# A change to a kernel

A Trainium2 kernel in raw Bass. Each change is traced through the code before it is run; then its result is given, and at the end why.

## The inputs

From the reference program:

~~~python
D_MODEL = 2048
BATCH = 1
SEQ = 256
DEPTH = 1
GRID_W = 64
N_META = 16
EPS = 1e-6
NEG_INF = -1e30
NA_HEADS = 8
NA_HEAD_DIM = 128
NA_WIN_ROWS = 8
NA_WIN_COLS = 16
NA_COL_BLOCK = 16
NA_KEY_COLS = NA_COL_BLOCK + NA_WIN_COLS
MLA_HEADS = 8
MLA_Q_RANK = 512
MLA_KV_RANK = 256
MLA_NOPE_DIM = 128
MLA_ROPE_DIM = 64
MLA_V_DIM = 128
MLA_QK_DIM = MLA_NOPE_DIM + MLA_ROPE_DIM
ROPE_THETA = 10000.0
Q_BLOCK = 128
D_FF = 5632
CONV_W = 3
NA_WIDTH = NA_HEADS * NA_HEAD_DIM
MLA_WIDTH = MLA_HEADS * MLA_V_DIM
D_MIX = NA_WIDTH + MLA_WIDTH
IN_COLS = 3 * NA_WIDTH + MLA_Q_RANK + MLA_KV_RANK + MLA_ROPE_DIM
IN_SPLITS = [NA_WIDTH, 2 * NA_WIDTH, 3 * NA_WIDTH, 3 * NA_WIDTH + MLA_Q_RANK, 3 * NA_WIDTH + MLA_Q_RANK + MLA_KV_RANK]
CONV_WIDTH = 3
CONV_GROUPS = 8
D_CONV = D_MODEL // 2
HGRN_HEADS = 8
HGRN_DK = 128
HGRN_DV = (D_MODEL // 2) // HGRN_HEADS
D_HGRN_K = HGRN_HEADS * HGRN_DK
D_HGRN_V = HGRN_HEADS * HGRN_DV
CHUNK = 64
N_MOD = 6
D_IN = sum(SPLITS)
def setup_inputs(seed=0):
    out = dict(first_inputs(seed))
    for name, value in second_inputs(seed + 1).items():
        if name != "x":
            out[name + "_2"] = value
    return out
def setup_inputs(seed=0):
    import zlib
    import numpy as np
    out = dict(_drawn_inputs(seed))
    spreads = {}
    factors = {'conv_b': 8.0,
     'b_ada_2': 3.462,
     'norm_mix_g_2': 8.0,
     'lb_param_2': 39.951,
     'gnorm_g_2': 200.0,
     'norm_ffn_g_2': 64.0,
     'norm_final_g_2': 21.337}
    for name, (base, spread) in spreads.items():
        noise = np.random.default_rng([zlib.crc32(name.encode()), seed]).standard_normal(out[name].shape)
        drawn = base * np.exp(spread * noise) if base else spread * noise
        out[name] = __import__('jax').numpy.asarray(drawn.astype(out[name].dtype))
    for name, factor in factors.items():
        out[name] = (out[name] * factor).astype(out[name].dtype)
    return out
~~~

## The kernel

This version passes the check below. Parts that the changes do not touch are left out, as marked.

~~~python
from contextlib import ExitStack
import numpy as np
import concourse.bass as bass
from concourse import mybir
F32 = mybir.dt.float32
F32R = mybir.dt.float32r
ALU = mybir.AluOpType
ACT = mybir.ActivationFunctionType
AX = mybir.AxisListType
P = 128
D = 2048
KD = D // P
META = 16
SEQ = 256
T = META + SEQ
# ... lines 16 to 20 left out
NEG = -1e30
WIN = 16
GRID = 64
# ... lines 24 to 29 stand in the diff
            ("b_ada", 96), ("mix2_g", 16), ("vw0", 8), ("vw1", 8), ("vw2", 8), ("lb0", 8), ("lb1", 8),
            ("gnorm_g", 1), ("ffn2_g", 16), ("fin_g", 16), ("c", 16)]
VEC = {}
# ... lines 33 to 36 left out
CONST_COLS = [("ident", 128), ("ones", 128), ("rot", 64), ("cos", T), ("sin", T), ("namask", 256),
# ... lines 38 to 43 left out
def constants():
# ... lines 45 to 49 left out
    rot = np.zeros((64, 64), np.float32)
# ... lines 51 to 77 left out
NGC = 3
X0, XQ, XKV, XB, XHID, XOC, XOH = "x", "q", "kv", "b", "hid", "oc", "oh"
PAIR = [(0, 128), (128, 128)]
Q0 = META - 2
QT = [(META, P), (META + P, P), (Q0, META - Q0)]
KT = [(META, P), (META + P, P), (0, META)]
class Gemm:
    def __init__(self, operand, t0, t1, tiles, banks):
        self.operand, self.t0, self.t1, self.tiles, self.banks = operand, t0, t1, tiles, banks
# ... lines 87 to 91 left out
    def add(key, w, k0, nk, c0, ncols, operand, t0, t1, tiles=PAIR, banks=None):
# ... lines 93 to 149 left out
SLABS, GEMMS, GEMM_ORDER = make_plan()
def ticks(nk):
# ... lines 152 to 160 stand in the diff
        gen = self.named.get(name)
        if gen in self.slow:
            self.slow.remove(gen)
    def resume(self, name):
        self.slow.append(self.named[name])
    def step(self, queue):
        active = list(queue)
        while active:
            for g in list(active):
                got = next(g, "end")
                if got == "end":
# ... lines 172 to 183 stand in the diff
def pause(n):
    for _ in range(n):
        yield
# ... lines 187 to 198 stand in the diff
NORM_SHIFT = [False, False, False, False, False, False, True, True]
NORM_X = [sum(NORM_CHUNKS[:n]) for n in range(9)]
NORM_HALF = [sum(NORM_CHUNKS[:n]) // 2 for n in range(9)]
NORM_Y = [sum(c // 2 for c, s in zip(NORM_CHUNKS[:n], NORM_SHIFT) if s) for n in range(9)]
N_IN, N_CQ, N_CKV, N_B, N_A, N_FFN1, N_MIX2, N_FFN2 = range(8)
PAIR_BASE = {N_IN: 0, N_CQ: 8, N_CKV: 10}
SQ_COUNT = {N_B: 8, N_A: 8, N_FFN1: 16, N_MIX2: 16, N_FFN2: 16, 8: 16}
SQ_ORDER = [N_B, N_A, N_FFN1, N_MIX2, N_FFN2, 8]
# ... lines 207 to 212 left out
def build(nc, A, out):
    ctx = ExitStack()
    with ctx:
# ... lines 216 to 218 left out
        def at(name, shape, dt, offset):
            size = 4 * int(np.prod(shape[1:]))
            assert offset + size <= limit, (name, offset, size, limit)
            return nc.alloc_sbuf_tensor_at(name, shape, dt, offset=offset), offset + size
        def sb(name, shape, dt=F32):
            t, cursor[0] = at(name, shape, dt, cursor[0])
            cursor[0] = (cursor[0] + 31) // 32 * 32
            return t
        def sem(name):
            return ctx.enter_context(nc.semaphore(name))
# ... lines 229 to 233 left out
        H = sb("H", [P, KD, T])
# ... lines 235 to 239 left out
        small = sb("small", [P, 256])
# ... lines 241 to 243 left out
        ada_off = cursor[0]
# ... lines 245 to 250 left out
        ps = [ctx.enter_context(nc.psum_tensor(f"ps{i}", [P, 512], F32)) for i in range(8)]
        PX = ps[4:8]
        first = [at(f"first{i}", [P, T], F32, arena + 4 * T * i)[0] for i in range(10)]
# ... lines 254 to 257 left out
        shared = cursor[0]
        cq = sb("cq", [P, 4, T])
# ... lines 260 to 268 stand in the diff
        keep, cursor[0] = cursor[0], ada_off
        na_sets[0] = [[sb(f"na0{n}{j}", [P, T]) for n in "qkv"] for j in range(2)]
        cursor[0] = keep
# ... lines 272 to 280 stand in the diff
        h2, off = at("h2", [P, 8, T], F32, off)
        assert off <= mla_end
# ... lines 283 to 312 left out
        def C(name, n, rows=P):
            return cst[0:rows, CST[name]:CST[name] + n]
# ... lines 315 to 357 left out
        s_h = [sem(f"h_landed{i}") for i in range(4)]
        s_vec, s_cst = sem("vec_landed"), sem("cst_landed")
        s_raw = [sem(f"raw_landed{i}") for i in range(NR)]
        s_hi, s_lo, s_slab = sem("slab_hi_split"), sem("slab_lo_split"), sem("slab_multiplied")
        s_part = sem("first_head_multiplied")
        s_bank = [sem(f"bank_read{b}") for b in range(4)]
        s_pa, s_pm, s_pd, s_pp = (sem(f"pair_{n}") for n in ("act_squared", "dve_squared", "added", "summed"))
        s_rs, s_rr = sem("root_taken"), sem("rstd_ready")
        s_nx, s_nh, s_ny = sem("norm_scaled"), sem("norm_hi"), sem("norm_shifted")
        s_nlv, s_nlp = sem("norm_lo_dve"), sem("norm_lo_pool")
        s_one, s_kp2, s_gq = sem("one_set"), sem("kpe_squared"), sem("gains_ready")
        s_krp, s_kr = sem("kpe_rotated"), sem("kpe_steps")
# ... lines 370 to 375 stand in the diff
        s_spread = sem("spread_written")
        s_sq = {"a": sem("square_taken"), "b": sem("square_taken_b")}
        s_sp = {"a": sem("square_added"), "b": sem("square_added_b")}
        s_ss = sem("squares_summed")
        s_h2 = [sem(f"residual_landed{i}") for i in range(2)]
        s_ada = [sem(f"ada_landed{i}") for i in range(NADA)]
        s_cact, s_acc, s_apm, s_mod, s_gain = (sem(n) for n in ("c_activated", "ada_added", "ada_transposed", "mod_ready", "gain_ready"))
        s_asum = sem("ada_summed")
        s_bd, s_be = sem("bound_steps"), sem("bound_exps")
        s_gca, s_gcd, s_silu = sem("conv_begun"), sem("conv_left"), sem("gate_activated")
        s_hidh, s_hidl = sem("hidden_hi"), sem("hidden_lo")
        s_mkl, s_mkp = sem("masks_landed"), sem("masks_ready")
        s_sig, s_hf = sem("hgrn_sigmoid"), sem("hgrn_forget")
        s_hpe, s_hact, s_hdve = sem("hgrn_pe"), sem("hgrn_act"), sem("hgrn_dve")
        s_ohh, s_ohl, s_och, s_ocl = (sem(n) for n in ("hgrn_out_hi", "hgrn_out_lo", "conv_out_hi", "conv_out_lo"))
        s_cy, s_cv = sem("taps_begun"), sem("taps_added")
        s_mg, s_mgh, s_mgl = sem("merged_ready"), sem("merged_hi"), sem("merged_lo")
        s_fp, s_fa, s_fd, s_out = sem("final_pool"), sem("final_act"), sem("final_dve"), sem("out_written")
        ROW = 7 * 31
# ... lines 395 to 399 left out
        def keys_na(j):
            return T if j < 2 else META
        def key_tiles(nk):
            return [t for t in range(3) if KT[t][0] < nk]
        def sync_program(sp):
            hT = A["hT"].rearrange("(c p) t -> p c t", p=P)
            for i in range(4):
                sp.dma_start(H[:, 4 * i:4 * i + 4, :], hT[:, 4 * i:4 * i + 4, :]).then_inc(s_h[i], 16)
            bias_at = {done(("na", p, 2)) + 2: p for p in range(4)}
            bias_n = [0, 0]
            def load_bias(p):
                rpb, mb = spread, A["na_meta_bias"]
                for j in range(2):
                    head = 2 * p + j
# ... lines 414 to 420 stand in the diff
                        dst = na_bias[j][64 * (r % 2):64 * (r % 2) + 64, r // 2, META:T].rearrange("p (a b) -> p a b", a=4)
                        sp.dma_start(dst, src).then_inc(s_bias[j], 16)
                    for t in range(2):
                        src = bass.AP(tensor=mb.tensor, offset=mb.offset + head * META, ap=[[0, P], [1, META]])
                        sp.dma_start(na_bias[j][:, t, 0:META], src).then_inc(s_bias[j], 16)
            sp.wait_ge(s_h[1], 16)
            for i, (w, kw, _, n, c0, ncols) in enumerate(SLABS):
                if i in bias_at:
                    load_bias(bias_at[i])
                if i == done((1, "down", 1, 7)) + 3:
                    sp.wait_ge(s_slab, done((1, "down", 1, 7)))
                    sp.dma_start(masks32[:, :], A["masks"]).then_inc(s_mkl, 16)
                if i >= NR:
                    sp.wait_ge(s_lo, 2 * (i - NR) + 2)
                view = A[w].rearrange("(c p) n -> p c n", p=P)[:, kw:kw + n, c0:c0 + ncols]
                sp.dma_start(raw[i % NR][:, 0:n * ncols].rearrange("p (c n) -> p c n", c=n), view).then_inc(s_raw[i % NR], 16)
            oT = out.rearrange("(c p) t -> p c t", p=P)
            for q in range(4):
                sp.wait_ge(s_fd, 3 * (q + 1))
# ... lines 440 to 442 left out
        def tensor_program(pe):
            lanes = Lanes()
            ada_done = [0]
            def gemm(key, ready=None, hold=False):
                g = GEMMS[key]
                x = OPERAND[g.operand]
                n = g.t1 - g.t0
                for j, b in enumerate(g.banks):
                    if g.use[j] > 1:
                        pe.wait_ge(s_bank[b], g.use[j] - 1)
                for i in g.slabs:
                    _, _, k0, nk, _, ncols = SLABS[i]
                    last = i == g.slabs[-1]
                    h = wh[i % NS][:, 0:nk * ncols].rearrange("p (c n) -> p c n", c=nk)
                    l = wl[i % NS][:, 0:nk * ncols].rearrange("p (c n) -> p c n", c=nk)
                    for c in range(nk):
                        k = k0 + c
                        if c == 0:
                            pe.wait_ge(s_lo, 2 * i + 1)
                        if c == nk // 2:
                            pe.wait_ge(s_lo, 2 * i + 2)
                        if ready is not None:
                            ready(k)
                        end = last and c == nk - 1
                        for j, (o, w) in enumerate(g.tiles):
                            dst = ps[g.banks[j]][0:w, 0:n]
                            pe.matmul(dst, h[:, c, o:o + w], x[:, 0, k, g.t0:g.t1], start=(k == 0), stop=False)
                            pe.matmul(dst, h[:, c, o:o + w], x[:, 1, k, g.t0:g.t1], start=False, stop=False)
                            m = pe.matmul(dst, l[:, c, o:o + w], x[:, 0, k, g.t0:g.t1], start=False, stop=end)
                            if c == nk - 1 and j == len(g.tiles) - 1:
                                m.then_inc(s_slab, 1)
                        if c in ticks(nk) and not (hold and last):
                            lanes.pump(c == nk - 1 or c == nk // 2 - 1)
            def gemm_by_head(key, ready=None):
                g = GEMMS[key]
                x = OPERAND[g.operand]
                (i,) = g.slabs
                _, _, _, nk, _, ncols = SLABS[i]
                h = wh[i % NS][:, 0:nk * ncols].rearrange("p (c n) -> p c n", c=nk)
                l = wl[i % NS][:, 0:nk * ncols].rearrange("p (c n) -> p c n", c=nk)
                for head in range(2):
                    for j in (2 * head, 2 * head + 1):
                        pe.wait_ge(s_bank[g.banks[j]], g.use[j] - 1)
                    for c in range(nk):
                        if head == 0 and c == 0:
                            pe.wait_ge(s_lo, 2 * i + 1)
                        if head == 0 and c == nk // 2:
                            pe.wait_ge(s_lo, 2 * i + 2)
                        if head == 0 and ready is not None:
                            ready(c)
                        for j in (2 * head, 2 * head + 1):
                            o, w = g.tiles[j]
                            dst = ps[g.banks[j]][0:w, 0:g.t1 - g.t0]
                            pe.matmul(dst, h[:, c, o:o + w], x[:, 0, c, g.t0:g.t1], start=(c == 0), stop=False)
                            pe.matmul(dst, h[:, c, o:o + w], x[:, 1, c, g.t0:g.t1], start=False, stop=False)
                            m = pe.matmul(dst, l[:, c, o:o + w], x[:, 0, c, g.t0:g.t1], start=False, stop=(c == nk - 1))
                        if c == nk - 1:
                            m.then_inc((s_part, s_slab)[head], 1)
                        if head == 1 and c in ticks(nk):
                            lanes.pump(c == nk - 1 or c == nk // 2 - 1)
            def normed(n):
                def ready(k):
                    if k % 2:
                        pe.wait_ge(s_nlp, NORM_HALF[n] + k // 2 + 1)
                    else:
                        pe.wait_ge(s_nlv, NORM_HALF[n] + k // 2 + 1)
                return ready
# ... lines 510 to 518 left out
            def square_sums(n):
                m = T - (NORM_T0[n] if n < 8 else 16)
                who = "b" if n == N_B else "a"
                count, bufs, bank = SQ_COUNT[n], sq_bufs(n), PX[2]
# ... lines 523 to 564 left out
            def mod_until(g):
                while ada_done[0] < g:
                    lanes.pump()
            def rstds(lane):
                bank, k2, q2 = PX[lane], lane_r[lane], lane_p[lane]
                pe.matmul(bank[:, 0:T], ones, k2[:, :], start=True, stop=True)
                for j, (t, _) in enumerate(QT):
# ... lines 572 to 578 stand in the diff
                yield MORE
                yield from pause(PAUSES[0])
                def scores(j):
                    o, w = QT[j]
                    for i, (l, r) in enumerate(qk):
                        m = pe.matmul(bank[0:w, 0:keys_of(j)], l[:, o:o + w], r[:, 0:keys_of(j)], start=(i == 0), stop=(i == len(qk) - 1))
# ... lines 585 to 590 stand in the diff
                    for _ in range(5):
                        yield MORE
                    yield from pause(PAUSES[1] if j < 2 else PAUSES[2])
                    pe.wait_ge(s_ldve[lane], event(DVE_EV, f"nm{j}", n))
                    for t in key_tiles(nk):
                        ko, kn = KT[t]
                        m = pe.transpose(bank[0:kn, P * t:P * t + w], pb[0:w, ko:ko + kn], ident[0:w, 0:w])
                    m.then_inc(s_lpe[lane], 1)
# ... lines 599 to 612 stand in the diff
                lane, n = 2 + j, p
                q, qr, k, kr, v = mla_q[j], mla_qr[j], mla_k[j], mla_kr[j], mla_v[j]
                yield from pause(PAUSES[4])
                pe.wait_ge(s_lpool[j], 2 * n + 2)
                rstds(lane)
                yield MORE
                yield MORE
                yield MORE
# ... lines 621 to 627 stand in the diff
            def na(j, p):
                lane, n = j, p
                q, k, v = sets_of(2 * p + j, j)
                yield from pause(PAUSES[4])
                if n == 0:
                    pe.wait_ge(s_kr, 4)
                pe.wait_ge(s_lact[lane], event(NA_ACT, "a3", n))
# ... lines 635 to 639 left out
                pe.wait_ge(s_lact[lane], event(NA_ACT, "sq", n))
# ... lines 641 to 643 left out
            x_in = normed(N_IN)
# ... lines 645 to 650 left out
            for o in ORDER:
                p = int(o[1])
# ... lines 653 to 660 stand in the diff
                        lanes.start("fin_b", finish(N_B, "mla0", "mla1"))
                    continue
                n = "qkv".index(o[0])
                gemm(("na", p, n))
                if o[0] == "v":
                    lanes.drain("na0", "na1")
                    lanes.start("na1", na(1, p), front=True)
                    lanes.start("na0", na(0, p), front=True)
            lanes.start("fin_a", finish(N_A, "na0", "na1"))
            lanes.drain("fin_b")
# ... lines 671 to 673 left out
            lanes.drain("fin_a")
# ... lines 675 to 690 left out
            def hgrn(p):
# ... lines 692 to 706 left out
                for lv in range(8):
                    bank = (bA, bB)[lv % 2]
# ... lines 709 to 780 left out
        def gpsimd_program(pool):
            lanes = Lanes()
            ada_done = [0]
            def gemm(key, hold=False):
                for i in GEMMS[key].slabs:
                    nk = SLABS[i][3]
                    last = i == GEMMS[key].slabs[-1]
                    for c in sorted(ticks(nk)):
                        if not (hold and last):
                            lanes.pump(c == nk - 1 or c == nk // 2 - 1)
# ... lines 791 to 803 left out
            def squares(n, i):
                who = "b" if n == N_B else "a"
                count, bufs = SQ_COUNT[n], sq_bufs(n)
                m = T - (NORM_T0[n] if n < 8 else 16)
                if 1 <= i < count - 2:
                    pool.wait_ge(s_sq[who], SQ_ACT[n] + i + 1)
                    if i > 1:
                        pool.wait_ge(s_sp[who], SQ_POOL[n] + i - 1)
                    acc = sq_acc(n)[:, 0:m]
                    pool.tensor_tensor(acc, acc, bufs[(i - 1) % len(bufs)][:, 0:m], ALU.add).then_inc(s_sp[who], 1)
# ... lines 814 to 825 left out
            def attend():
                yield MORE
                yield from pause(PAUSES[0])
                for j in range(3):
                    for _ in range(5):
                        yield MORE
                    yield from pause(PAUSES[1] if j < 2 else PAUSES[2])
                    yield MORE
                    yield from pause(PAUSES[3])
                    yield MORE
                    yield MORE
# ... lines 837 to 850 left out
            def na(j, p):
                pool.wait_ge(s_bias[j], 96 * (p + 1))
                pool.tensor_tensor(na_bias[j][:, :, META:T], na_bias[j][:, :, META:T],
                                   C("namask", 256).unsqueeze(1).to_broadcast([P, 2, 256]), ALU.add).then_inc(s_nab[j], 1)
# ... lines 855 to 857 left out
                yield from pause(PAUSES[5])
                yield from attend()
                squares(N_A, 2 * p + j)
            def ada():
                w = A["w_ada_2"].rearrange("(c p) n -> p c n", p=P)
                def fetch(i):
                    g, k = divmod(i, 16)
                    if i >= NADA:
# ... lines 866 to 872 stand in the diff
                for i in range(24 * 16):
                    g, k = divmod(i, 16)
# ... lines 875 to 880 left out
            def mod_until(g):
                while ada_done[0] < g:
                    lanes.pump()
            pool.memset(small[:, 251:252], 1.0).then_inc(s_one, 1)
            for h in range(HEADS):
                src = bass.AP(tensor=A["na_rpb"].tensor, offset=A["na_rpb"].offset + h * 465 + 4 * 31, ap=[[0, GRID], [1, ROW]])
                pool.dma_start(spread[h].rearrange("(a b) -> a b", a=GRID), src).then_inc(s_spread, 16)
# ... lines 888 to 891 left out
            pool.wait_ge(s_cst, 16)
            for o in ORDER:
                p = int(o[1])
# ... lines 895 to 902 stand in the diff
                        lanes.start("fin_b", finish(N_B, "mla0", "mla1"))
                    continue
                gemm(("na", p, "qkv".index(o[0])))
                if o[0] == "v":
                    lanes.drain("na0", "na1")
                    lanes.start("na1", na(1, p), front=True)
                    lanes.start("na0", na(0, p), front=True)
            lanes.start("fin_a", finish(N_A, "na0", "na1"))
# ... lines 911 to 917 stand in the diff
            pool.dma_start(H[:, 8:16, :], hT[:, 8:16, :]).then_inc(s_h2[1], 16)
            lanes.start("ada", ada(), slow=True)
            for g in range(8):
                gemm(("outb", g))
            lanes.drain("fin_a")
            for g in range(8):
                gemm(("outa", g), hold=(g == 7))
                for j in range(2):
                    squares(N_FFN1, 2 * g + j)
# ... lines 927 to 976 left out
        def scalar_program(act):
            lanes = Lanes()
            halves = [0]
            def split(upto):
                while halves[0] < min(upto, 2 * len(SLABS)):
                    i, h = divmod(halves[0], 2)
                    nk, ncols = SLABS[i][3], SLABS[i][5]
                    part = slice((0, nk // 2)[h] * ncols, (nk // 2, nk)[h] * ncols)
# ... lines 985 to 990 left out
            def gemm(key, hold=False):
                for i in GEMMS[key].slabs:
                    nk = SLABS[i][3]
                    held = hold and i == GEMMS[key].slabs[-1]
                    split(2 * (i + 1) if held else 2 * (i + 2) + 1)
                    for c in range(nk):
                        if held:
                            continue
                        if c in ticks(nk):
                            lanes.pump(c == nk - 1 or c == nk // 2 - 1)
                        if c == nk // 2 - 1:
                            split(2 * (i + 3))
# ... lines 1003 to 1052 left out
            def squares(n, i, src, source_sem, value):
                who = "b" if n == N_B else "a"
                count, bufs = SQ_COUNT[n], sq_bufs(n)
                m = T - (NORM_T0[n] if n < 8 else 16)
                act.wait_ge(source_sem, value)
                if i == 0:
                    act.activation(sq_acc(n)[:, 0:m], src, ACT.Square).then_inc(s_sq[who], 1)
                else:
                    if i > len(bufs):
                        act.wait_ge(s_sp[who], SQ_POOL[n] + i - len(bufs))
                    act.activation(bufs[(i - 1) % len(bufs)][:, 0:m], src, ACT.Square).then_inc(s_sq[who], 1)
# ... lines 1064 to 1080 left out
            def evac(key, j, w, dst, part=0):
                if part:
                    act.wait_ge(s_part, part)
                else:
                    act.wait_ge(s_slab, done(key))
# ... lines 1086 to 1092 stand in the diff
                act.activation(vt[:, 0:2, :], bank[:, 0:256].rearrange("p (a b) -> p a b", a=2), ACT.Copy)
                act.activation(vt[0:META, 2, :], bank[0:META, 256:384], ACT.Copy).then_inc(s_lact[lane], 1)
                yield from pause(PAUSES[0])
                for j, (o, w) in enumerate(QT):
                    nk = keys_of(j)
                    yield MORE
                    yield MORE
                    yield MORE
                    src, p_, sc = bank[0:w, 0:nk], pb[0:w, 0:nk], rq[0:w, j:j + 1]
                    if DVE_EV is NA_DVE:
                        src, sc = p_, 1.0
                    act.wait_ge(s_ldve[lane], event(DVE_EV, f"mx{j}", n))
                    act.activation(p_, src, ACT.Exp, bias=cc[0:w, 0:1], scale=sc, accum_out=cc[0:w, 1:2]).then_inc(s_lact[lane], 1)
                    yield MORE
                    yield MORE
                    yield from pause(PAUSES[1] if j < 2 else PAUSES[2])
# ... lines 1109 to 1120 stand in the diff
                yield MORE
                act.wait_ge(s_lpe[lane], event(PE_EV, "rs", n))
                act.activation(r[:, :], bank[:, 0:T], ACT.Sqrt, bias=eps, scale=1.0 / size).then_inc(s_lact[lane], 1)
                act.activation(rq, bank[:, 400:403], ACT.Sqrt, bias=eps, scale=1.0 / size).then_inc(s_lact[lane], 1)
                yield MORE
# ... lines 1126 to 1132 stand in the diff
                yield from pause(PAUSES[4])
                yield from rstds(lane, MLA_PE, n, 192)
# ... lines 1135 to 1142 stand in the diff
                if n == 0:
                    act.wait_ge(s_kr, 4)
                act.wait_ge(*last_use(("na", p, 0), j))
                act.activation(lane_p[lane][:, Q0:T], q[:, Q0:T], ACT.Square).then_inc(s_lact[lane], 1)
                act.wait_ge(*last_use(("na", p, 1), j))
                act.activation(lane_r[lane][:, :], k[:, :], ACT.Square).then_inc(s_lact[lane], 1)
                yield from pause(PAUSES[4])
# ... lines 1150 to 1157 stand in the diff
            ready_sqrt()
            pair_squares(N_IN)
# ... lines 1160 to 1163 left out
            for g in range(2):
                gemm(("cq", g))
                for j in range(2):
                    evac(("cq", g), j, P, cq[:, 2 * g + j, Q0:T])
            gemm(("ckv", 0))
            for j in range(2):
                evac(("ckv", 0), j, P, ckv[:, j, :])
            gemm(("kpe", 0))
            evac(("kpe", 0), 0, 64, kpe[:, :])
# ... lines 1173 to 1177 left out
            for o in ORDER:
                p = int(o[1])
# ... lines 1180 to 1197 stand in the diff
                        lanes.start("fin_b", finish(N_B, done(("kvup", 3)), "mla0", "mla1"))
                    continue
                n = "qkv".index(o[0])
                gemm(("na", p, n))
                for j in range(2):
                    evac(("na", p, n), j, P, na_sets[p % 2][j][n][:, GEMMS[("na", p, n)].t0:T])
                if o[0] == "v":
                    lanes.drain("na0", "na1")
# ... lines 1206 to 1208 left out
            lanes.drain("fin_b")
# ... lines 1210 to 1215 left out
            lanes.drain("fin_a")
# ... lines 1217 to 1221 left out
            def ffn(b):
                gc_use = 2 * HALF * (b - 1)
                for f in range(2):
                    for g in range(HALF // 2):
# ... lines 1226 to 1235 left out
                        for j in range(2):
                            u = first_use + j
                            gc, src = gct[u % NGC], ps[j]
# ... lines 1239 to 1296 left out
            for p in range(4):
                for n in "qfig":
# ... lines 1299 to 1303 left out
                    for j in range(2):
                        src, dst = ps[GEMMS[key].banks[j]][:, 0:SEQ], set_of(p)[n][:, j, :]
# ... lines 1306 to 1378 left out
        def vector_program(dve):
# ... lines 1380 to 1382 left out
            def split(upto):
                while halves[0] < min(upto, 2 * len(SLABS)):
                    i, h = divmod(halves[0], 2)
                    nk, ncols = SLABS[i][3], SLABS[i][5]
                    part = slice((0, nk // 2)[h] * ncols, (nk // 2, nk)[h] * ncols)
# ... lines 1388 to 1390 left out
            def gemm(key, hold=False):
                for i in GEMMS[key].slabs:
                    nk = SLABS[i][3]
                    held = hold and i == GEMMS[key].slabs[-1]
                    split(2 * (i + 1) if held else 2 * (i + 2) + 1)
                    for c in range(nk):
                        if held:
                            continue
                        if c in ticks(nk):
                            lanes.pump(c == nk - 1 or c == nk // 2 - 1)
                        if c == nk // 2 - 1:
                            split(2 * (i + 3))
# ... lines 1403 to 1477 left out
            def key_rope():
# ... lines 1479 to 1482 left out
                dve.tensor_tensor(lane_r[1][0:64, 0:T], PX[1][0:64, 0:T], sin, ALU.mult).then_inc(s_kr, 1)
                dve.tensor_tensor(kpe[:, :], kpe[:, :], cos, ALU.mult).then_inc(s_kr, 1)
                dve.wait_ge(s_kr, 3)
                dve.tensor_tensor(kpe[:, :], kpe[:, :], lane_r[1][0:64, 0:T], ALU.add).then_inc(s_kr, 1)
            def attend(lane, PE_EV, ACT_EV, DVE_EV, n, bias, keys_of):
                bank, pb, cc = PX[lane], lane_p[lane], lane_c[lane]
                rq = cc[:, 4:7]
                yield MORE
                yield from pause(PAUSES[0])
                for j, (o, w) in enumerate(QT):
                    nk = keys_of(j)
# ... lines 1494 to 1501 stand in the diff
                        dve.wait_ge(s_ldve[lane], event(DVE_EV, f"mr{j}", n))
                        dve.tensor_reduce(cc[0:w, 0:1], p_, AX.X, ALU.max, negate=True).then_inc(s_ldve[lane], 1)
                    else:
                        dve.tensor_reduce(cc[0:w, 3:4], src, AX.X, ALU.max, negate=True).then_inc(s_ldve[lane], 1)
                        yield MORE
                        dve.wait_ge(s_ldve[lane], event(DVE_EV, f"mr{j}", n))
                        dve.tensor_tensor(cc[0:w, 0:1], cc[0:w, 3:4], sc, ALU.mult).then_inc(s_ldve[lane], 1)
                    yield MORE
                    yield MORE
                    dve.wait_ge(s_lact[lane], event(ACT_EV, f"ex{j}", n))
                    dve.reciprocal(cc[0:w, 2:3], cc[0:w, 1:2]).then_inc(s_ldve[lane], 1)
                    yield MORE
                    dve.wait_ge(s_ldve[lane], event(DVE_EV, f"rc{j}", n))
                    dve.tensor_scalar(p_, p_, cc[0:w, 2:3], None, ALU.mult).then_inc(s_ldve[lane], 1)
# ... lines 1516 to 1520 left out
            def rstds(lane, ACT_EV, n):
                r, rq = lane_r[lane], lane_c[lane][:, 4:7]
                yield MORE
                yield MORE
                dve.wait_ge(s_lact[lane], event(ACT_EV, "sk", n))
                dve.reciprocal(r[:, :], r[:, :]).then_inc(s_ldve[lane], 1)
                dve.wait_ge(s_lact[lane], event(ACT_EV, "sq", n))
                dve.reciprocal(rq, rq).then_inc(s_ldve[lane], 1)
                yield MORE
            def mla(j, p):
# ... lines 1531 to 1537 stand in the diff
                dve.wait_ge(s_ldve[lane], event(MLA_DVE, "rq", n))
                dve.scalar_tensor_tensor(out=k[:, :], in0=k[:, :], scalar=gq[:, 4:5], in1=r[:, :], op0=ALU.mult, op1=ALU.mult).then_inc(s_ldve[lane], 1)
                dve.tensor_tensor(kr[:, :], kpe[:, :], r[0:64, :], ALU.mult).then_inc(s_ldve[lane], 1)
                yield from pause(PAUSES[5])
                dve.wait_ge(s_lpe[lane], event(MLA_PE, "rope", n))
                dve.tensor_tensor(sqa[0:64, Q0:T], PX[lane][0:64, 0:T - Q0], sin[:, Q0:T], ALU.mult).then_inc(s_ldve[lane], 1)
                dve.tensor_tensor(qr, qr, cos[:, Q0:T], ALU.mult).then_inc(s_ldve[lane], 1)
                dve.wait_ge(s_ldve[lane], event(MLA_DVE, "rc", n))
                dve.tensor_tensor(qr, qr, sqa[0:64, Q0:T], ALU.add).then_inc(s_ldve[lane], 1)
                yield from pause(PAUSES[6])
# ... lines 1548 to 1587 left out
            def gain_of(k, name, groups):
                dst = one_sc[:, 16 * k:16 * k + 16]
# ... lines 1590 to 1594 left out
            def residual(key, j, c, t0, scale=None, old=None):
                s, use = last_use(key, j)
                new = ps[GEMMS[key].banks[j]][:, 0:T - t0]
                dst = H[:, c, t0:T]
# ... lines 1599 to 1619 left out
            for o in ORDER:
                p = int(o[1])
                if o[0] == "m":
# ... lines 1623 to 1631 stand in the diff
                        lanes.start("fin_b", finish(N_B, "mla0", "mla1"))
                    continue
                gemm(("na", p, "qkv".index(o[0])))
                if o[0] == "v":
                    lanes.drain("na0", "na1")
                    lanes.start("na1", na(1, p), front=True)
                    lanes.start("na0", na(0, p), front=True)
            lanes.start("fin_a", finish(N_A, "na0", "na1"))
            lanes.drain("fin_b")
# ... lines 1641 to 1678 left out
            def ffn(b):
                gc_use = 2 * HALF * (b - 1)
                for f in range(2):
                    for g in range(HALF // 2):
# ... lines 1683 to 1685 left out
                        if b == 1:
                            for j in range(2):
                                u = first_use + j
                                n = HALF * f + 2 * g + j
                                gc, src = gct[u % NGC], ps[j]
# ... lines 1691 to 1730 left out
            def hgrn(p):
# ... lines 1732 to 1754 left out
                for lv in range(8):
                    bank = (bA, bB)[lv % 2]
# ... lines 1757 to 1802 left out
            for p in range(4):
                for n in "qfig":
                    key = (n, p)
                    gemm(key)
                    for j in range(2):
                        d, src, c = set_of(p)[n][:, j, :], ps[GEMMS[key].banks[j]][:, 0:SEQ], 2 * p + j
# ... lines 1809 to 1943 left out
~~~

## The check

Each version is built for the chip and then run in the instruction-level simulator with its race detector on. The run must end, and the outputs must be finite and agree with the reference within bounds. A version can fail by a data race, a semaphore race, a deadlock, NaN or inf, wrong values, a read of memory that it has not written, or a refusal by the build. The simulator fills memory that was never written with NaN and refuses most reads of bytes that still belong to an earlier tile.

## Change 1, to the kernel above

~~~diff
--- before.py
+++ after.py
@@ -24,6 +24,7 @@
 SLAB = 2048
 ORDER = "q0 m0 k0 v0 q1 m1 k1 v1 m2 q2 k2 v2 m3 q3 k3 v3".split()
 PAUSES = [1, 3, 2, 1, 2, 3, 2]
+LAST_SCORES = PAUSES[4] + PAUSES[5] + PAUSES[6] + PAUSES[0] + 2 * (PAUSES[1] + PAUSES[3]) + 1
 LEVELS = [1, 2, 4, 8, 16, 32, 64]
 VEC_ROWS = [("mix_g", 16), ("na_q_g", 1), ("na_k_g", 1), ("cq_g", 4), ("ckv_g", 2), ("mq_g", 2), ("mk_g", 2),
             ("na_out_g", 8), ("mla_out_g", 8), ("ffn_g", 16), ("cw0", 44), ("cw1", 44), ("cw2", 44), ("cb", 44),
@@ -152,9 +153,10 @@
     return {c for c in range(nk) if (c + 1) * 4 % nk == 0 or c == nk - 1}
 class Lanes:
     def __init__(self):
-        self.slow, self.quick, self.named = [], [], {}
+        self.slow, self.quick, self.named, self.pumps = [], [], {}, {}
     def start(self, name, gen, slow=False, front=False):
         self.named[name] = gen
+        self.pumps[gen] = 0
         queue = self.slow if slow else self.quick
         queue.insert(0 if front else len(queue), gen)
     def stop(self, name):
@@ -172,12 +174,16 @@
                     queue.remove(g)
                 if got != MORE:
                     active.remove(g)
+                    self.pumps[g] += 1
     def pump(self, everything=True):
         if everything:
             self.step(self.slow)
         self.step(self.quick)
     def running(self, *names):
         return any(self.named.get(n) in self.slow or self.named.get(n) in self.quick for n in names if n in self.named)
+    def reach(self, pumps, *names):
+        while any(self.running(n) and self.pumps[self.named[n]] < pumps for n in names):
+            self.pump()
     def drain(self, *names):
         while self.running(*names):
             self.pump()
@@ -187,12 +193,12 @@
 def emit(gen):
     for _ in gen:
         pass
-MLA_ACT = ["a1", "a2", "a3", "sk", "sq", "vt", "ex0", "pt0", "out0", "ex1", "pt1", "out1", "ex2", "pt2", "out2"]
+MLA_ACT = ["a1", "a2", "a3", "sk", "sq", "vt", "ex0", "pt0", "ex1", "pt1", "ex2", "pt2", "out"]
 MLA_DVE = ["n2", "rk", "rq", "n3", "n4", "ra", "rc", "rt", "mr0", "mx0", "rc0", "nm0", "mr1", "mx1", "rc1", "nm1", "mr2", "mx2", "rc2", "nm2"]
-MLA_PE = ["rs", "rope", "vt", "s0", "pt0", "s1", "pt1", "s2", "pt2", "pv2"]
-NA_ACT = ["a1", "a3", "sk", "sq", "vt", "ex0", "pt0", "out0", "ex1", "pt1", "out1", "ex2", "pt2", "out2"]
+MLA_PE = ["rs", "rope", "vt", "s0", "pt0", "s1", "pt1", "s2", "pt2", "pv"]
+NA_ACT = ["a1", "a3", "sk", "sq", "vt", "ex0", "pt0", "ex1", "pt1", "ex2", "pt2", "out"]
 NA_DVE = ["rk", "rq", "n3", "mr0", "mx0", "rc0", "nm0", "mr1", "mx1", "rc1", "nm1", "mr2", "mx2", "rc2", "nm2"]
-NA_PE = ["rs", "vt", "s0", "pt0", "s1", "pt1", "s2", "pt2", "pv2"]
+NA_PE = ["rs", "vt", "s0", "pt0", "s1", "pt1", "s2", "pt2", "pv"]
 def event(names, name, n):
     return n * len(names) + names.index(name) + 1
 NORM_CHUNKS = [16, 4, 2, 8, 8, 16, 16, 16]
@@ -260,9 +266,9 @@
         ckv = sb("ckv", [P, 2, T])
         cursor[0] = shared
         mla_q = [sb(f"mla_q{i}", [P, T]) for i in range(2)]
-        mla_qr = [sb(f"mla_qr{i}", [64, T]) for i in range(2)]
+        mla_qr = [sb(f"mla_qr{i}", [P, T]) for i in range(2)]
         mla_k = [sb(f"mla_k{i}", [P, T]) for i in range(2)]
-        mla_kr = [sb(f"mla_kr{i}", [64, T]) for i in range(2)]
+        mla_kr = [sb(f"mla_kr{i}", [P, T]) for i in range(2)]
         mla_v = [sb(f"mla_v{i}", [P, T]) for i in range(2)]
         mla_end = cursor[0]
         na_sets = [None, [[sb(f"na1{n}{j}", [P, T]) for n in "qkv"] for j in range(2)]]
@@ -272,9 +278,10 @@
         na_bias = [sb(f"na_bias{j}", [P, 2, T]) for j in range(2)]
         lane_vt = [sb(f"vt{j}", [P, 3, P]) for j in range(4)]
         lane_p = [sb(f"lp{j}", [P, T]) for j in range(4)]
-        lane_pt = [sb(f"lpt{j}", [P, 3, P]) for j in range(4)]
+        arena_pt = sb("lpt", [P, 3, 2, T - Q0])
+        lane_pt = [arena_pt[:, 0], arena_pt[:, 1], at("lpt2", [P, 2, T - Q0], F32, ada_off + 6 * T * 4)[0], arena_pt[:, 2]]
         lane_r = [sb(f"lr{j}", [P, T]) for j in range(4)]
-        lane_c = [sb(f"lc{j}", [P, 8]) for j in range(4)]
+        lane_c = [small[:, 128 + 8 * j:136 + 8 * j] for j in range(4)]
         out_a, _ = at("out_a", [P, 8, T], F32, hoff)
         out_b, _ = at("out_b", [P, 8, T], F32, hoff + 8 * T * 4)
         xb, off = at("xb", [P, 2, 8, T], F32R, arena)
@@ -370,6 +377,7 @@
         s_lpe = [sem(f"lane_pe{i}") for i in range(4)]
         s_lact = [sem(f"lane_act{i}") for i in range(4)]
         s_ldve = [sem(f"lane_dve{i}") for i in range(4)]
+        s_pad = sem("rotary_padded")
         s_lpool = [sem(f"lane_squares_added{j}") for j in range(2)]
         s_nab = [sem(f"bias_masked{j}") for j in range(2)]
         s_bias = [sem(f"bias_landed{j}") for j in range(2)]
@@ -414,7 +422,7 @@
                     if p == 0:
                         sp.wait_ge(s_spread, 16 * HEADS)
                     else:
-                        sp.wait_ge(s_lact[j], event(NA_ACT, "out2", p - 1))
+                        sp.wait_ge(s_lact[j], event(NA_ACT, "out", p - 1))
                     for r in range(4):
                         src = bass.AP(tensor=rpb.tensor, offset=rpb.offset + head * GRID * ROW + (3 - r) * 31 + 15,
                                       ap=[[ROW - 1, GRID], [31, 4], [1, GRID]])
@@ -572,7 +580,7 @@
                     m = pe.matmul(bank[:, 400 + j:401 + j], q2[:, t:t + P], ones[:, 0:1], start=True, stop=True)
                 m.then_inc(s_lpe[lane], 1)
             def attend(lane, ACT_EV, DVE_EV, n, v, qk, keys_of):
-                bank, pb, ptb, vt = PX[lane], lane_p[lane], lane_pt[lane], lane_vt[lane]
+                bank, pb, ptb, pt2, vt = PX[lane], lane_p[lane], lane_pt[lane], lane_r[lane], lane_vt[lane]
                 for j, (o, w) in enumerate(KT):
                     m = pe.transpose(bank[0:w, P * j:P * j + P], v[:, o:o + w], ident)
                 m.then_inc(s_lpe[lane], 1)
@@ -585,6 +593,8 @@
                     m.then_inc(s_lpe[lane], 1)
                 pe.wait_ge(s_lact[lane], event(ACT_EV, "vt", n))
                 pe.wait_ge(s_ldve[lane], event(DVE_EV, "rt" if DVE_EV is MLA_DVE else "n3", n))
+                if DVE_EV is MLA_DVE and n == 0:
+                    pe.wait_ge(s_pad, 4)
                 scores(0)
                 for j, (o, w) in enumerate(QT):
                     nk = keys_of(j)
@@ -599,14 +609,13 @@
                     yield MORE
                     yield from pause(PAUSES[3])
                     pe.wait_ge(s_lact[lane], event(ACT_EV, f"pt{j}", n))
-                    tiles = key_tiles(nk)
-                    for i, t in enumerate(tiles):
-                        kn = KT[t][1]
-                        m = pe.matmul(bank[:, 384:384 + w], vt[0:kn, t, :], ptb[0:kn, t, 0:w], start=(i == 0), stop=(i == len(tiles) - 1))
                     if j < 2:
                         scores(j + 1)
                     else:
-                        m.then_inc(s_lpe[lane], 1)
+                        c = 0 if nk == T else META - Q0
+                        pe.matmul(bank[:, 0:T - Q0], vt[0:META, 2, :], pt2[0:META, 0:T - Q0], start=True, stop=False)
+                        pe.matmul(bank[:, c:T - Q0], vt[:, 0, :], ptb[:, 0, c:T - Q0], start=False, stop=False)
+                        pe.matmul(bank[:, c:T - Q0], vt[:, 1, :], ptb[:, 1, c:T - Q0], start=False, stop=True).then_inc(s_lpe[lane], 1)
                     yield MORE
                     yield MORE
             def mla(j, p):
@@ -621,7 +630,7 @@
                 yield from pause(PAUSES[5])
                 pe.wait_ge(s_ldve[lane], event(MLA_DVE, "n2", n))
                 pe.wait_ge(s_lact[lane], event(MLA_ACT, "sq", n))
-                pe.matmul(PX[lane][0:64, 0:T - Q0], C("rot", 64, 64), qr[:, Q0:T], start=True, stop=True).then_inc(s_lpe[lane], 1)
+                pe.matmul(PX[lane][0:64, 0:T - Q0], C("rot", 64, 64), qr[0:64, Q0:T], start=True, stop=True).then_inc(s_lpe[lane], 1)
                 yield from pause(PAUSES[6])
                 pe.wait_ge(s_ldve[lane], event(MLA_DVE, "ra", n))
                 yield from attend(lane, MLA_ACT, MLA_DVE, n, v, [(q, k), (qr, kr)], lambda j: T)
@@ -653,8 +662,9 @@
                 if o[0] == "m":
                     lanes.drain("latent", "key_rope")
                     gemm_by_head(("qup", p), normed(N_CQ) if p == 0 else None)
+                    lanes.reach(LAST_SCORES, "mla0", "mla1")
+                    gemm_by_head(("kvup", p), normed(N_CKV) if p == 0 else None)
                     lanes.drain("mla0", "mla1")
-                    gemm_by_head(("kvup", p), normed(N_CKV) if p == 0 else None)
                     lanes.start("mla1", mla(1, p), front=True)
                     lanes.start("mla0", mla(0, p), front=True)
                     if p == 3:
@@ -866,7 +876,7 @@
                         pool.wait_ge(s_acc, i - NADA + 1)
                     pool.dma_start(ada_raw[i % NADA][:, :], w[:, k, 512 * g:512 * g + 512]).then_inc(s_ada[i % NADA], 16)
                 for lane in range(4):
-                    pool.wait_ge(s_lact[lane], event(NA_ACT, "out2", 2) if lane < 2 else event(MLA_ACT, "out2", 3))
+                    pool.wait_ge(s_lact[lane], event(NA_ACT, "out", 2) if lane < 2 else event(MLA_ACT, "out", 3))
                 for i in range(AHEAD):
                     fetch(i)
                 yield
@@ -895,8 +905,9 @@
                 if o[0] == "m":
                     lanes.drain("latent")
                     gemm(("qup", p))
+                    lanes.reach(LAST_SCORES, "mla0", "mla1")
+                    gemm(("kvup", p))
                     lanes.drain("mla0", "mla1")
-                    gemm(("kvup", p))
                     lanes.start("mla1", mla(1, p), front=True)
                     lanes.start("mla0", mla(0, p), front=True)
                     if p == 3:
@@ -911,7 +922,7 @@
             lanes.drain("fin_b")
             hT = A["hT"].rearrange("(c p) t -> p c t", p=P)
             for lane in (2, 3):
-                pool.wait_ge(s_lact[lane], event(MLA_ACT, "out2", 3))
+                pool.wait_ge(s_lact[lane], event(MLA_ACT, "out", 3))
             pool.dma_start(h2[:, :, :], hT[:, 0:8, :]).then_inc(s_h2[0], 16)
             pool.wait_ge(s_nlv, NORM_HALF[N_B + 1])
             pool.wait_ge(s_nlp, NORM_HALF[N_B + 1])
@@ -1086,7 +1097,7 @@
                 s, use = last_use(key, j)
                 act.activation(dst, ps[GEMMS[key].banks[j]][0:w, 0:GEMMS[key].t1 - GEMMS[key].t0], ACT.Copy).then_inc(s, 1)
             def attend(lane, PE_EV, DVE_EV, n, dst, keys_of):
-                bank, pb, ptb, vt, cc = PX[lane], lane_p[lane], lane_pt[lane], lane_vt[lane], lane_c[lane]
+                bank, pb, ptb, pt2, vt, cc = PX[lane], lane_p[lane], lane_pt[lane], lane_r[lane], lane_vt[lane], lane_c[lane]
                 rq = cc[:, 4:7]
                 yield MORE
                 act.wait_ge(s_lpe[lane], event(PE_EV, "vt", n))
@@ -1109,12 +1120,13 @@
                     yield MORE
                     act.wait_ge(s_lpe[lane], event(PE_EV, f"pt{j}", n))
                     if len(key_tiles(nk)) == 3:
-                        act.activation(ptb[:, 0:2, 0:w], bank[:, 0:256].rearrange("p (a b) -> p a b", a=2)[:, :, 0:w], ACT.Copy)
-                    act.activation(ptb[0:META, 2, 0:w], bank[0:META, 256:256 + w], ACT.Copy).then_inc(s_lact[lane], 1)
+                        act.activation(ptb[:, :, o - Q0:o - Q0 + w], bank[:, 0:256].rearrange("p (a b) -> p a b", a=2)[:, :, 0:w], ACT.Copy)
+                    act.activation(pt2[0:META, o - Q0:o - Q0 + w], bank[0:META, 256:256 + w], ACT.Copy).then_inc(s_lact[lane], 1)
                     yield from pause(PAUSES[3])
                     yield MORE
-                    act.wait_ge(s_lpe[lane], event(PE_EV, f"s{j + 1}" if j < 2 else "pv2", n))
-                    act.activation(dst[:, o:o + w], bank[:, 384:384 + w], ACT.Copy).then_inc(s_lact[lane], 1)
+                    if j == 2:
+                        act.wait_ge(s_lpe[lane], event(PE_EV, "pv", n))
+                        act.activation(dst, bank[:, 0:T - Q0], ACT.Copy).then_inc(s_lact[lane], 1)
                     yield MORE
             def rstds(lane, PE_EV, n, size):
                 bank, r, rq = PX[lane], lane_r[lane], lane_c[lane][:, 4:7]
@@ -1126,7 +1138,7 @@
             def mla(j, p):
                 lane, n, head = 2 + j, p, 2 * p + j
                 sqa, sqb = lane_p[lane], lane_pt[lane][0:64, :, :].rearrange("p a b -> p (a b)")[:, 0:T]
-                for dst, src, key, b in ((sqa[:, Q0:T], mla_q[j][:, Q0:T], "qup", 2 * j), (sqb[:, Q0:T], mla_qr[j][:, Q0:T], "qup", 2 * j + 1),
+                for dst, src, key, b in ((sqa[:, Q0:T], mla_q[j][:, Q0:T], "qup", 2 * j), (sqb[:, Q0:T], mla_qr[j][0:64, Q0:T], "qup", 2 * j + 1),
                                          (lane_r[lane][:, :], mla_k[j][:, :], "kvup", 2 * j)):
                     act.wait_ge(*last_use((key, p), b))
                     act.activation(dst, src, ACT.Square).then_inc(s_lact[lane], 1)
@@ -1135,8 +1147,8 @@
                 yield MORE
                 yield from pause(PAUSES[5])
                 yield from pause(PAUSES[6])
-                yield from attend(lane, MLA_PE, MLA_DVE, n, out_b[:, head, :], lambda j: T)
-                squares(N_B, head, out_b[:, head, Q0:T], s_lact[lane], event(MLA_ACT, "out2", n))
+                yield from attend(lane, MLA_PE, MLA_DVE, n, out_b[:, head, Q0:T], lambda j: T)
+                squares(N_B, head, out_b[:, head, Q0:T], s_lact[lane], event(MLA_ACT, "out", n))
             def na(j, p):
                 lane, n, head = j, p, 2 * p + j
                 q, k, v = sets_of(head, j)
@@ -1150,8 +1162,8 @@
                 yield from rstds(lane, NA_PE, n, 128)
                 yield MORE
                 yield from pause(PAUSES[5])
-                yield from attend(lane, NA_PE, NA_DVE, n, out_a[:, head, :], keys_na)
-                squares(N_A, head, out_a[:, head, Q0:T], s_lact[lane], event(NA_ACT, "out2", n))
+                yield from attend(lane, NA_PE, NA_DVE, n, out_a[:, head, Q0:T], keys_na)
+                squares(N_A, head, out_a[:, head, Q0:T], s_lact[lane], event(NA_ACT, "out", n))
             act.dma_start(vec[:, :], A["vecs"]).then_inc(s_vec, 16)
             act.dma_start(cst[:, :], A["consts"]).then_inc(s_cst, 16)
             act.wait_ge(s_one, 1)
@@ -1180,18 +1192,21 @@
                 if o[0] == "m":
                     lanes.drain("latent")
                     gemm(("qup", p))
-                    lanes.drain("mla0", "mla1")
+                    lanes.reach(LAST_SCORES, "mla0", "mla1")
                     if p == 0:
                         act.wait_ge(s_nx, NORM_X[N_CKV + 1])
                     for j in range(2):
+                        if p:
+                            act.wait_ge(s_lpe[2 + j], event(MLA_PE, "s2", p - 1))
                         part = 0 if j else 2 * p + 1
                         evac(("qup", p), 2 * j, P, mla_q[j][:, Q0:T], part)
-                        evac(("qup", p), 2 * j + 1, 64, mla_qr[j][:, Q0:T], part)
+                        evac(("qup", p), 2 * j + 1, 64, mla_qr[j][0:64, Q0:T], part)
                     gemm(("kvup", p))
                     for j in range(2):
                         part = 0 if j else 2 * p + 2
                         evac(("kvup", p), 2 * j, P, mla_k[j][:, :], part)
                         evac(("kvup", p), 2 * j + 1, P, mla_v[j][:, :], part)
+                    lanes.drain("mla0", "mla1")
                     lanes.start("mla1", mla(1, p), front=True)
                     lanes.start("mla0", mla(0, p), front=True)
                     if p == 3:
@@ -1494,8 +1509,6 @@
                     yield MORE
                     src, p_, sc = bank[0:w, 0:nk], pb[0:w, 0:nk], rq[0:w, j:j + 1]
                     dve.wait_ge(s_lpe[lane], event(PE_EV, f"s{j}", n))
-                    if j:
-                        dve.wait_ge(s_lact[lane], event(ACT_EV, f"out{j - 1}", n))
                     if bias is not None:
                         dve.scalar_tensor_tensor(out=p_, in0=src, scalar=sc, in1=bias(j), op0=ALU.mult, op1=ALU.add).then_inc(s_ldve[lane], 1)
                         yield MORE
@@ -1531,7 +1544,7 @@
                 lane, n = 2 + j, p
                 qr, k, kr, r, sqa = mla_qr[j], mla_k[j], mla_kr[j], lane_r[lane], lane_p[lane]
                 dve.wait_ge(s_lact[lane], event(MLA_ACT, "a2", n))
-                qr = qr[:, Q0:T]
+                qr, kr = qr[0:64, Q0:T], kr[0:64, :]
                 dve.tensor_scalar(qr, qr, gq[0:64, 1:2], None, ALU.mult).then_inc(s_ldve[lane], 1)
                 yield from pause(PAUSES[4])
                 yield from rstds(lane, MLA_ACT, n)
@@ -1623,9 +1636,13 @@
                     lanes.drain("latent", "key_rope")
                     if p == 0:
                         dve.wait_ge(s_kr, 4)
+                        dve.wait_ge(s_nx, NORM_X[N_CKV + 1])
+                        for x in mla_qr + mla_kr:
+                            dve.memset(x[64:P, :], 0.0).then_inc(s_pad, 1)
                     gemm(("qup", p))
+                    lanes.reach(LAST_SCORES, "mla0", "mla1")
+                    gemm(("kvup", p))
                     lanes.drain("mla0", "mla1")
-                    gemm(("kvup", p))
                     lanes.start("mla1", mla(1, p), front=True)
                     lanes.start("mla0", mla(0, p), front=True)
                     if p == 3:
~~~

### Trace

1. Hunks in order.
   - `LAST_SCORES`, `Lanes.pumps` and `reach`: a count of non-MORE yields per generator.
   - Event lists: `out0` to `out2` become one `out`, and `pv2` becomes `pv`.
   - `mla_qr`, `mla_kr`: 64 to 128 rows.
   - `lane_pt`: three views of `arena_pt`, plus `lpt2` at `ada_off + 6*T*4`.
   - `lane_c`: columns 128 to 159 of `small`.
   - New semaphore `s_pad`.
   - Bias load, `ada` and `h2` waits are renamed to `out`.
   - PE `attend`: one PV product after the third tile, with `pt2 = lane_r[lane]`. Rope takes `qr[0:64]`.
   - All engines: `reach`, then `kvup`, then `drain`.
   - ACT: `pt` copies go to new columns, there is one `out` copy, and the `qup` evacuation waits on `s2`.
   - DVE: the `out{j-1}` wait is removed and four memsets are added.

2. Count behind `LAST_SCORES`. With `PAUSES = [1,3,2,1,2,3,2]` it is 2+3+2+1+2*(3+1)+1 = 17. On PE, `mla` makes 2, 3 and 2 plain yields, `attend` 1, and trips j=0 and j=1 make 3+1 each. So `scores(2)` is issued after yield 16 and before yield 17, and a lane stopped at its 17th plain yield has issued `s2`. On ACT the 17th yield lies after `ex2` and before the `pt2` copy. The increment `self.pumps[g] += 1` sits under `if got != MORE`, as the count needs. At p=0 the names are unknown, so `running` is false and the lookup is skipped.

3. Can the early `reach` deadlock? ACT evacuates `qup` only after `s_lpe >= s2`.
   - PE issues `s2` before its `kvup`. It needs ACT `pt1` and DVE `nm1`; ACT has passed `ex2` by its `reach`, so `pt1` is already in its queue, and DVE's printed `nm` precedes the corresponding pause.
   - PE's `kvup` head waits on `s_bank`, supplied by ACT's `qup` evacuation, which needs `s2` and PE's `qup` product.
   - The remaining `pt2` and `pv` are pumped before `kvup` on both engines, by the end of the `qup` gemm, ahead of that evacuation.
   No cycle appears. Some pauses in the DVE and Pool lanes are unprinted; the printed ones match.

4. Does early evacuation overwrite live operands? `mla_q`, `mla_qr`, `mla_k` and `mla_kr` are last read by `s2`. `mla_v` is last read by the `vt` transposes, earlier on PE. ACT waits for both lanes' `s2`: lane 2 before its two `qup` copies, lane 3 before its own, and both before any `kvup` copy. At p=1 the value is event("s2", 0) = 8, in the list rs, rope, vt, s0, pt0, s1, pt1, s2. The Trainium skill says PE matmuls complete in program order, so the count means what it says. Closed.

5. New PV product, run by hand. `Q0 = 14`, `T - Q0 = 258`.
   - Tile 0 (o=16) fills columns 2..129, tile 1 columns 130..257, tile 2 (o=14, w=2) columns 0..1.
   - MLA has three key tiles every time, so all 258 columns of `ptb` are written. NA j=2 has `nk = 16`, so `ptb` columns 0..1 stay unwritten, and `c = 2` skips them.
   - `pt2[0:16]` is written in all columns in both cases.
   - The first matmul starts over 0:258 and sets the bits; the next two add over c:258. The Trainium skill says a matmul without the first flag adds where bits are set, so columns 0..1 keep the meta term alone, which is right for NA.
   The bank, 258 fp32, fits 512.

6. Is `lane_r` free when ACT writes `pt2`? DVE reads `r` in `n3` and, for MLA, `n4`. `scores(0)` waits on `rt` or `n3`, both behind those reads on DVE, and `pt0` follows `s0`. The next head's square into `lane_r` comes after ACT's own wait on `pv`. Closed.

7. The removed DVE wait on `out{j-1}`. It kept DVE reads of scores away from ACT's copy at columns 384.., which no longer exists. The other accesses hold: `s{j+1}` is issued after PE waits on ACT `pt{j}`, so DVE's bank read comes after ACT's. `pb` is rewritten only after `s{j}`, which follows PE's transposes of the old contents. The PV write to columns 0:258 waits on ACT `pt2`, the last reader of that bank.

8. Padding. `scores` now contracts 128 rows of `qr` and `kr`. Rows 64..127 are zeroed by four memsets, each incrementing `s_pad`, and PE waits for 4 at n=0 in both lanes. Writers of the tiles use rows 0:64 only: the evacuation, the DVE slices, the rope. Columns 0..13 of `qr` rows 0:64 are unwritten, but queries start at 14. Partition start 64 is a legal quadrant.

9. Do the memsets race with `cq`? `mla_qr` shares bytes with `cq[2]` and `cq[3]`. DVE waits `s_nx >= NORM_X[3] = 16+4+2 = 22`, the same value ACT waits for before overwriting that region. If the left-out norm code scaled `cq` in place, low-half reads would come later than `s_nx`; the ACT evacuation also has the `qup` product behind it, the memset does not. The name "norm_scaled" and the separate operand `XQ` point to a staging buffer, but those lines are left out. The wait cannot stall on DVE itself, since `latent` has been drained first.

10. Space and overlays. `lpt` takes 3*2*258*4 = 6192 bytes, 6208 rounded, against 6144 + 128 before for `lpt` and `lc`: a shrink. `lpt2` starts where the six `na_sets[0]` tiles end. The `ada` fetches wait for `out` at 2 on lanes 0 and 1 and at 3 on lanes 2 and 3, so `lpt2` is finished. Columns 128..159 of `small` depend on left-out views; the one printed use is column 251. `sqb` flattens 2*258 = 516 columns and takes 272, which fits.

11. Output. `dst = out_b[:, head, Q0:T]` receives 258 columns from `bank[:, 0:258]`, and the column order matches o - Q0. `squares` waits on `out`, the last ACT event. The next head's first ACT event follows it, so `rstds` on PE cannot overwrite the bank early.

12. Weighing. Nothing printed leads to a failure. The riskiest new access is the early evacuation over `mla_q` and `mla_k`, closed by `act.wait_ge(s_lpe[2 + j], event(MLA_PE, "s2", p - 1))`. The memset over `cq` bytes and the columns of `small` rest on unprinted lines and leave some doubt. The forecast is a pass.

Verdict before the run: it passes the check (chance of passing: 77 in 100).

### Result

The version passed the check. It also gave the right result on a Trainium2 chip.

## Why change 1 passed

A near version failed with a data race:

~~~text
RaceCondition: Serialization hazard (Pool instruction with Q7 core 4 writing SBUF partitions 64-79 then Pool instruction with Q7 core 0 writing SBUF partitions 64-79): the earlier instruction is Pool instruction #25 and engine Pool is only synchronized with Pool instructions through #24 when the current instruction issues; two Q7 cores both reading, or both writing, the same 16 SBUF partitions at the same time can corrupt data and hang the Pool engine (seen on trn2 hardware). Make the Pool engine wait for the earlier instruction's completion before it issues the current one.
Earlier instruction:
[cut]
~~~

From that version to this one:

~~~diff
--- before.py
+++ after.py
@@ -905,8 +905,4 @@
                 if o[0] == "m":
                     lanes.drain("latent")
-                    if p == 0:
-                        pool.wait_ge(s_nx, NORM_X[N_CKV + 1])
-                        for x in mla_qr + mla_kr:
-                            pool.memset(x[64:P, :], 0.0).then_inc(s_pad, 1)
                     gemm(("qup", p))
                     lanes.reach(LAST_SCORES, "mla0", "mla1")
@@ -1641,4 +1637,7 @@
                     if p == 0:
                         dve.wait_ge(s_kr, 4)
+                        dve.wait_ge(s_nx, NORM_X[N_CKV + 1])
+                        for x in mla_qr + mla_kr:
+                            dve.memset(x[64:P, :], 0.0).then_inc(s_pad, 1)
                     gemm(("qup", p))
                     lanes.reach(LAST_SCORES, "mla0", "mla1")
~~~

The change widens `mla_qr` and `mla_kr` to 128 rows, and `scores` multiplies all of them, so rows 64 to 127 must be zero first. The passing version does this on the Vector engine: `dve.wait_ge(s_nx, NORM_X[N_CKV + 1])`, four `dve.memset(x[64:P, :], 0.0).then_inc(s_pad, 1)`, and on PE `pe.wait_ge(s_pad, 4)` before the first `scores(0)`.

The near version issued the same four memsets from Pool. Its message reports Pool core 4 writing partitions 64-79, then core 0 writing the same partitions, with Pool synchronized only through #24 while the earlier write is #25. Cores are counted from the operand's start partition, so `x[64:P, :]` puts partitions 64-79 on core 0, whereas a full-height Pool operand puts them on core 4. The earlier instruction is cut off; likely it is a full-height Pool write issued before the first memset. `pool.wait_ge(s_nx, ...)` did not cover Pool's own #25.

Moving the memsets to DVE removes the shifted core map, and no printed Pool instruction touches these rows from partition 64. The early `qup` evacuation is a separate risk, held by `act.wait_ge(s_lpe[2 + j], event(MLA_PE, "s2", p - 1))`.

The trace in hindsight. The forecast was right. Steps 4 and 8 decide it: the `s2` wait before evacuation, and the `s_pad` wait before the padded rows are read. `LAST_SCORES` recounts to 17, `NORM_X[3]` to 22, `s2` to event 8, and `lpt` to 6192 bytes. Step 8 considers only where partition 64 is legal and not which engine writes there, which is where the near version broke. Step 9 leaned on the name "norm_scaled" and left-out lines, and step 10 on unprinted views of `small`; the passing run settles both doubts for the simulator, and the chip run gave the right result. Step 3 also rested on pauses left out.

To carry over. When a memset or other compute on a partition range that starts above 0 is put on Pool, count the Q7 cores from that start and check that Pool waits for its own earlier instruction on those partitions; a wait on another engine's semaphore need not cover it.
